# A change to a kernel

A Trainium2 kernel in raw Bass. Each change is traced through the code before it is run; then its result is given, and at the end why.

## The inputs

From the reference program:

~~~python
D_MODEL = 1024
BATCH = 1
SEQ = 512
DEPTH = 1
CHUNK = 64
Q_BLOCK = 128
EPS = 1e-6
H_M = 4
W_M = D_MODEL // 2
DH_M = W_M // H_M
CONV_K = 4
H_F = 8
W_F = D_MODEL // 2
DH_F = W_F // H_F
D_FF = (8 * D_MODEL + 3 * 256 - 1) // (3 * 256) * 256
IN_SIZES = (W_M, W_M, W_M, W_M, H_M, H_M, W_F, W_F, W_F, H_F, D_MODEL, D_MODEL)
N_IN = sum(IN_SIZES)
MF_OFF = 4 * W_M + H_M
FF_OFF = 4 * W_M + 2 * H_M + 3 * W_F
kernel_name = "hybrid_mlstm_fox_block"
_drawn_inputs = setup_inputs
def setup_inputs(seed: int = 0) -> dict:
    key = jax.random.key(seed)
    ks = jax.random.split(key, 16)
    def dense(k, shape, fan_in):
        return jax.random.normal(k, shape, jnp.float32) * fan_in ** -0.5
    def gain(k, shape):
        return 1.0 + 0.02 * jax.random.normal(k, shape, jnp.float32)
    x = jax.random.normal(ks[0], (BATCH, SEQ, D_MODEL), jnp.float32)
    norm1_g = gain(ks[1], (DEPTH, D_MODEL))
    w_in = dense(ks[2], (DEPTH, D_MODEL, N_IN), D_MODEL)
    b_in = 0.02 * jax.random.normal(ks[3], (DEPTH, N_IN), jnp.float32)
    b_in = b_in.at[:, MF_OFF:MF_OFF + H_M].add(jnp.linspace(3.0, 6.0, H_M))
    b_in = b_in.at[:, FF_OFF:FF_OFF + H_F].add(jnp.linspace(2.0, 6.0, H_F))
    conv_w = dense(ks[4], (DEPTH, CONV_K, 2 * W_M), CONV_K)
    conv_b = 0.02 * jax.random.normal(ks[5], (DEPTH, 2 * W_M), jnp.float32)
    mlstm_norm_g = gain(ks[6], (DEPTH, W_M))
    w_br_mlstm = dense(ks[7], (DEPTH, W_M, D_MODEL), W_M)
    w_br_fox = dense(ks[8], (DEPTH, W_F, D_MODEL), W_F)
    w_out = dense(ks[9], (DEPTH, D_MODEL, D_MODEL), D_MODEL)
    norm2_g = gain(ks[10], (DEPTH, D_MODEL))
    w_gate = dense(ks[11], (DEPTH, D_MODEL, D_FF), D_MODEL)
    w_up = dense(ks[12], (DEPTH, D_MODEL, D_FF), D_MODEL)
    w_down = dense(ks[13], (DEPTH, D_FF, D_MODEL), D_FF)
    norm_f_g = gain(ks[14], (D_MODEL,))
    return {"x": x, "norm1_g": norm1_g, "w_in": w_in, "b_in": b_in,
            "conv_w": conv_w, "conv_b": conv_b, "mlstm_norm_g": mlstm_norm_g,
            "w_br_mlstm": w_br_mlstm, "w_br_fox": w_br_fox, "w_out": w_out,
            "norm2_g": norm2_g, "w_gate": w_gate, "w_up": w_up, "w_down": w_down,
            "norm_f_g": norm_f_g}
def setup_inputs(seed=0):
    import zlib
    import numpy as np
    out = dict(_drawn_inputs(seed))
    spreads = {}
    factors = {'norm1_g': 4.34,
     'conv_b': 52.859,
     'mlstm_norm_g': 8.0,
     'norm2_g': 4.102,
     'norm_f_g': 8.235}
    for name, (base, spread) in spreads.items():
        noise = np.random.default_rng([zlib.crc32(name.encode()), seed]).standard_normal(out[name].shape)
        drawn = base * np.exp(spread * noise) if base else spread * noise
        out[name] = jnp.asarray(drawn.astype(out[name].dtype))
    for name, factor in factors.items():
        out[name] = (out[name] * factor).astype(out[name].dtype)
    return out
~~~

## The kernel

This version passes the check below. Parts that the changes do not touch are left out, as marked.

~~~python
import numpy as np
import concourse.bass as bass
from concourse import mybir
from contextlib import ExitStack
F32 = mybir.dt.float32
F32R = mybir.dt.float32r
BF16 = mybir.dt.bfloat16
ACT = mybir.ActivationFunctionType
ALU = mybir.AluOpType
AX = mybir.AxisListType
P = 128
D = 1024
SEQ = 512
ROWS = SEQ // P
KD = D // P
HALF = D // 2
H_M, H_F = 4, 8
W_M = W_F = D // 2
DH_M, DH_F = W_M // H_M, W_F // H_F
KB = W_M // P
CONV_K = 4
D_FF = 2816
F_BLOCKS = D_FF // P
EPS = 1e-6
LANES = H_M + H_F
# ... lines 26 to 37 left out
RING = 4
STAGES = 2
AHEAD = 2
GRAN = 1024
def block_kernel(nc, x, norm1_g, w_in, b_in, conv_w, conv_b, mlstm_norm_g, w_br_mlstm,
# ... lines 43 to 46 left out
    w_g, w_u, w_d = w_gate[0], w_up[0], w_down[0]
# ... lines 48 to 50 left out
    slots, granules = [], []
    def slot(views, loads):
        for view in views:
            granules.append((len(slots), view))
        slots.append((len(granules), loads))
    def whole(n):
        return lambda st: st.rearrange("p (k c) -> p k c", k=n)
    def column_slot(w, col):
        src = w[:, col:col + 2 * P].rearrange("(k p) c -> p k c", p=P)
        views = [lambda st, j=j: whole(KD)(st)[:, :, j * P:(j + 1) * P] for j in range(2)]
        if not slots:
            half = KD // 2
            slot(views, [(lambda st, n=n: views[0](st)[:, n * half:(n + 1) * half, :], src[:, n * half:(n + 1) * half, 0:P])
                         for n in range(2)] + [(views[1], src[:, :, P:2 * P])])
        else:
            slot(views, [(whole(KD), src)])
    def row_slot(w, block, col):
        src = w[block * P:(block + 4) * P, col:col + HALF].rearrange("(k p) c -> p k c", p=P)
        slot([lambda st, j=j: whole(4)(st)[:, 2 * j:2 * j + 2, :] for j in range(2)],
             [(whole(4), src)])
# ... lines 71 to 77 left out
    G_GATE = len(granules)
# ... lines 79 to 89 left out
    for i in range(4):
        column_slot(w_in, C_FQK + 2 * P * i)
    G_MO = len(granules)
    for i in range(2):
        column_slot(w_in, C_MO + 2 * P * i)
    G_BR = len(granules)
    for i in range(4):
        column_slot(w_in, C_GM + 2 * P * i)
        column_slot(w_in, C_GF + 2 * P * i)
        slot([lambda st, j=j: whole(KD)(st)[:, :, j * P:(j + 1) * P] for j in range(2)],
             [(lambda st, n=n: whole(KD)(st)[:, n * KB:(n + 1) * KB, :],
               w[:, 2 * P * i:2 * P * (i + 1)].rearrange("(k p) c -> p k c", p=P))
              for n, w in enumerate((w_bm, w_bf))])
    G_OUT = len(granules)
    S_OUT = len(slots)
    for half in range(2):
# ... lines 106 to 114 stand in the diff
    for i in range(0, 2 * D_GRAN, 2):
        slot([lambda st, j=j: whole(4)(st)[:, 2 * j:2 * j + 2, :] for j in range(2)],
             [(lambda st, j=j: whole(4)(st)[:, 2 * j:2 * j + 2, :],
               w_d[f * P:(f + 2) * P, half * HALF:(half + 1) * HALF]
               .rearrange("(k p) c -> p k c", p=P))
              for j, (half, f) in enumerate(down[i:i + 2])])
    N_GRAN = len(granules)
    ctx = ExitStack()
    with ctx:
        base = (nc.sbuf_base + 31) // 32 * 32
        def at(name, shape, dtype, offset):
            return nc.alloc_sbuf_tensor_at(name, shape, dtype, offset=base + offset)
        K = 1024
# ... lines 128 to 132 left out
        B = A + 16896
        hT_hi = at("hT_hi", [P, KD, SEQ], F32R, B)
        hT_lo = at("hT_lo", [P, KD, SEQ], F32R, B + 16 * K)
        C = B + 32 * K
        stage = [at(f"stage{i}", [P, 2 * GRAN], F32, C + 8 * K * i) for i in range(STAGES)]
        C += 8 * K * STAGES
        w_hi = [at(f"w_hi{i}", [P, GRAN], F32R, C + 8 * K * i) for i in range(RING)]
        w_lo = [at(f"w_lo{i}", [P, GRAN], F32R, C + 8 * K * i + 4 * K) for i in range(RING)]
        G = C + 8 * K * RING
# ... lines 142 to 144 left out
        W = G + 8 * K
        work = [at(f"work{i}", [P, SEQ], F32, W + 2 * K * i) for i in range(6)]
        square_out = at("square_out", [P, D], F32, W + 8 * K)
        pT = at("pT", [P, 2, SEQ], F32, W)
        R = W + 12 * K
# ... lines 150 to 163 left out
        z_pad = at("z_pad", [P, CONV_K - 1 + SEQ], F32, R + 64 * K)
        gain_row = at("gain_row", [P, HALF], F32, R + 32 * K)
        N_E = sum(SEQ - P * j for j in range(ROWS))
        decay = [at(f"decay{i}", [P, N_E], F32, R + 56 * K + 5 * K * i) for i in range(2)]
        rows_both = at("rows_both", [P, 10 * P], F32R, R + 72 * K)
        m_both = at("m_both", [P, SEQ], F32R, R + 77 * K)
        m_rows = work[0]
        probs = [at(f"probs{i}", [P, SEQ], F32, R + 80 * K + 2 * K * i) for i in range(4)]
        mo_half_tanh = at("mo_half_tanh", [P, SEQ], F32, R + 70 * K)
        stab_masked = [at(f"stab_masked{i}", [P, SEQ], F32, R + 82 * K + 2 * K * i) for i in range(2)]
        vec_raw = at("vec_raw", [N_VEC, P], F32, R + 82 * K)
        upper = at("upper", [P, P], F32, R + 86 * K)
        ones = at("ones", [P, P], F32, R + 86 * K + 512)
        mixT_hi = at("mixT_hi", [P, KD, SEQ], F32R, R)
# ... lines 178 to 185 stand in the diff
            n = int(np.prod(shape[1:])) * (2 if dtype == BF16 else 4)
            t = at(name, shape, dtype, small_at[0])
            small_at[0] += (n + 31) // 32 * 32
            assert base + small_at[0] <= nc.sbuf_usable_end, small_at[0]
            return t
        ident = small("ident", [P, P])
        ident_b = small("ident_b", [P, P], BF16)
# ... lines 193 to 203 left out
        before = small("before", [P, ROWS, H_M])
# ... lines 205 to 218 left out
        psum = [ctx.enter_context(nc.psum_tensor(f"bank{i}", [P, 512], F32)) for i in range(8)]
        def sem(name):
            return ctx.enter_context(nc.semaphore(name))
        x_in = [sem(f"x_in{r}") for r in range(ROWS)]
        gain1_in, vec_in, gbias_in, vbias_in = (sem(n) for n in ("gain1_in", "vec_in", "gbias_in", "vbias_in"))
        first_in = [sem(f"first_in{n}") for n in range(2)]
        first_hi, first_lo = sem("first_hi"), sem("first_lo")
        gained, last_half = sem("gained"), sem("last_half")
        gain_spread = sem("gain_spread")
        gain2_in, gain3_in, xagain_in = sem("gain2_in"), sem("gain3_in"), sem("xagain_in")
        stage_in = [sem(f"stage_in{i}") for i in range(STAGES)]
        hi_split, lo_split, used = sem("hi_split"), sem("lo_split"), sem("granule_used")
        consts = sem("consts")
        vec_T, vec_ready = sem("vec_T"), sem("vec_ready")
        norm = [{n: sem(f"{n}_{i}") for n in ("squared", "summed", "rstd_ready", "xn_ready", "xn_T",
                                              "hT_hi_ready", "hT_lo_ready")} for i in range(3)]
        z_padded, conv_tap, conv_tanh, qk_ready = (sem(n) for n in ("z_padded", "conv_tap", "conv_tanh", "qk_ready"))
        v_ready, v_ones = sem("v_ready"), sem("v_ones")
        qk_hi_ready, qk_lo_ready = sem("qk_hi_ready"), sem("qk_lo_ready")
        fq_ready, fk_ready, mo_tanh, o_ready = (sem(n) for n in ("fq_ready", "fk_ready", "mo_tanh", "o_ready"))
        gate_rows_ready, gates_T, gates_ready = sem("gate_rows_ready"), sem("gates_T"), sem("gates_ready")
        gate_abs, gate_exp, gate_ln, log_f_ready = (sem(n) for n in ("gate_abs", "gate_exp", "gate_ln", "log_f_ready"))
        cum_done, frame_step, frame_T = sem("cum_done"), sem("frame_step"), sem("frame_T")
        rows_hi_ready, rows_lo_ready, rows_low_half = sem("rows_hi_ready"), sem("rows_lo_ready"), sem("rows_low_half")
        before_copied, m_scan, m_hi_ready, m_lo_ready = (sem(n) for n in ("before_copied", "m_scan", "m_hi_ready", "m_lo_ready"))
        m_columns, m_step, floor_ready = (sem(n) for n in ("m_columns", "m_step", "floor_ready"))
        m_spread, s_m, decay_exp, m_masked, weighted = (sem(n) for n in ("m_spread", "s_m", "decay_exp", "m_masked", "weighted"))
        num_m, den_step, h_m, h_squared, h_mean, h_rstd, y_m = (sem(n) for n in ("num_m", "den_step", "h_m", "h_squared", "h_mean", "h_rstd", "y_m"))
        y_mT, y_m32, ymT_hi_ready, ymT_lo_ready = (sem(n) for n in ("y_mT", "y_m32", "ymT_hi_ready", "ymT_lo_ready"))
        logits, fox_max, fox_exp, fox_norm, fox_T, fox_pv = (sem(n) for n in ("logits", "fox_max", "fox_exp", "fox_norm", "fox_T", "fox_pv"))
        fox_PT = [sem("fox_PT_high"), sem("fox_PT_low")]
        yfT_hi_ready, yfT_lo_ready = sem("yfT_hi_ready"), sem("yfT_lo_ready")
# ... lines 251 to 256 stand in the diff
            return i * (i + 1) // 2 + j
        def decay_at(j):
            return sum(SEQ - P * n for n in range(j))
        def wait_stage(eng, g):
            s = granules[g][0]
# ... lines 262 to 272 stand in the diff
        def half_keys(tile, q, low):
            blocks = tile[:, :, 0:(q + 1) * P].rearrange("p h (j t) -> p h j t", t=P)
            return blocks[:, :, :, low * HALF_ARRAY:(low + 1) * HALF_ARRAY]
        def half_rows(bank, q):
            return bank[:, 0:2 * (q + 1) * HALF_ARRAY].rearrange("p (h j t) -> p h j t", h=2, t=HALF_ARRAY)
        def normed(hT, bank, i, r, half):
            if i == 1:
                lo = r * P + half * HALF_ARRAY
                return (hT[:, :, lo:lo + HALF_ARRAY], psum[bank][:, :].rearrange("p (k c) -> p k c", k=KD))
            return (hT[:, 4 * half:4 * half + 4, r * P:(r + 1) * P], psum[bank][:, :].rearrange("p (k c) -> p k c", k=4))
        @block.sync
        def _(sp):
            def load_slot(s):
                for n, (view, src) in enumerate(slots[s][1]):
                    landed = first_in[n] if s == 0 and n < 2 else stage_in[s % STAGES]
                    sp.dma_start(view(stage[s % STAGES][:, :]), src).then_inc(landed, 16)
# ... lines 289 to 328 left out
        def _(pool):
# ... lines 330 to 389 left out
            for i in range(H_M + 1):
# ... lines 391 to 397 left out
                if i < H_M:
# ... lines 399 to 402 left out
                    pool.tensor_tensor(work[2][:, :], work[h % 2][:, :], work[h % 2][:, :],
                                       ALU.mult).then_inc(h_squared, 1)
# ... lines 405 to 408 left out
        def _(act):
            def square(i, src, r, halves):
                for half in halves:
# ... lines 412 to 414 left out
                    act.activation(square_out[:, 0:HALF], src[:, r, half * HALF:(half + 1) * HALF], ACT.Square,
                                   scale=D ** -0.5, accum_out=square_sum[:, r, half:half + 1]).then_inc(norm[i]["squared"], 1)
                    count_squares[i] += 1
            count_squares = [0, 0, 0]
            def take_hT_hi(i, r, halves=(0, 1)):
                for half in halves:
                    act.wait_ge(norm[i]["xn_T"], 2 * r + half + 1)
                    bank = norm_bank(i, r, half)
                    hi, rows = normed(hT_hi, bank, i, r, half)
                    act.activation(hi, rows, ACT.Copy).then_inc(norm[i]["hT_hi_ready"], 1)
# ... lines 425 to 434 stand in the diff
            def square_row(r):
                act.wait_ge(x_in[r], 16)
                if r:
                    act.wait_ge(norm[0]["squared"], r)
                act.activation(square_out[:, :], x_nat[:, r, :], ACT.Square, scale=D ** -0.5,
                               accum_out=square_sum[:, r, 0:1]).then_inc(norm[0]["squared"], 1)
# ... lines 441 to 443 left out
            for n, done in enumerate((first_hi, hi_split)):
                k = slice(n * KD // 2, (n + 1) * KD // 2)
                act.wait_ge(first_in[n], 16)
                act.activation(ring(w_hi, 0)[:, k, :], staged(0)[:, k, :], ACT.Copy).then_inc(done, 1)
# ... lines 448 to 583 left out
            for c in range(4):
                for n in range(6):
# ... lines 586 to 589 left out
                    act.wait_ge(used, g + 1)
# ... lines 591 to 593 left out
                    else:
                        b = 2 * c + n - 4
                        act.wait_ge(mix_step, 3 * b + 3)
                        act.activation(mixT_hi[:, b, :], mix_sum[b % 2][:, :], ACT.Copy, scale=0.5).then_inc(mix_hi_ready, 1)
            for n in range(6):
                split_hi(G_OUT + AHEAD + n)
# ... lines 600 to 602 left out
            for r in range(ROWS):
                if r == ROWS - 1:
                    for n in range(2):
                        split_hi(G_FFN + n)
                act.wait_ge(x1_ready, ROWS + r + 1)
                square(1, x1, r, (1,))
                if r >= 1:
# ... lines 610 to 634 stand in the diff
                        square(2, x1, r, (0,))
            for n in range(AHEAD):
                split_hi(N_GRAN - AHEAD + n)
            for r in range(ROWS):
                act.wait_ge(x2_ready, ROWS + r + 1)
                square(2, x1, r, (1,))
            act.wait_ge(gained, 2)
            act.wait_ge(norm[2]["rstd_ready"], ROWS)
            act.activation(x1[:, ROWS - 1, HALF:D], work[1][:, :], ACT.Copy,
                           scale=rstd[:, ROWS - 1:ROWS]).then_inc(last_half, 1)
        @block.vector
        def _(dve):
            def mean_of_squares(i, r, n_squares):
                dve.wait_ge(norm[i]["squared"], n_squares)
                dve.scalar_tensor_tensor(out=mean_sq[:, r:r + 1], in0=square_sum[:, r, 0:1], scalar=EPS,
                                         in1=square_sum[:, r, 1:2], op0=ALU.add, op1=ALU.add).then_inc(norm[i]["summed"], 1)
            def normalise(i, src, r, gain, dst):
                dve.wait_ge(norm[i]["rstd_ready"], r + 1)
                dve.scalar_tensor_tensor(out=dst, in0=src[:, r, :], scalar=rstd[:, r:r + 1], in1=gain[:, :],
                                         op0=ALU.mult, op1=ALU.mult).then_inc(norm[i]["xn_ready"], 1)
            def take_hT_lo(i, r, halves=(0, 1)):
                for half in halves:
                    dve.wait_ge(norm[i]["hT_hi_ready"], lo_count(i, r, half))
                    bank = norm_bank(i, r, half)
                    hi, rows = normed(hT_hi, bank, i, r, half)
                    lo, _ = normed(hT_lo, bank, i, r, half)
                    dve.tensor_tensor(lo, rows, hi.bitcast(F32), ALU.subtract).then_inc(norm[i]["hT_lo_ready"], 1)
            def split_lo(g):
                if g >= N_GRAN:
                    return
                dve.wait_ge(hi_split, g + 1)
                if g == 1:
                    dve.wait_ge(lo_split, 1)
                if g == G_GATE:
                    n = LANES + H_M
# ... lines 670 to 676 stand in the diff
                if r >= 2:
                    dve.wait_ge(norm[0]["xn_T"], 2 * (r - 1))
                for half in range(2):
                    cols = slice(half * HALF, (half + 1) * HALF)
                    dve.wait_ge(gain_spread, half + 1)
                    dve.scalar_tensor_tensor(out=xn[r % 2][:, cols], in0=x_nat[:, r, cols], scalar=rstd[:, r:r + 1],
                                             in1=psum[GAIN_BANKS[half]][:, :], op0=ALU.mult,
                                             op1=ALU.mult).then_inc(norm[0]["xn_ready"], 1)
# ... lines 685 to 689 left out
            split_lo(1)
# ... lines 691 to 698 left out
            dve.tensor_scalar(vec_half[:, :], psum[0][:, 0:N_VEC], 0.5, None, ALU.mult).then_inc(vec_ready, 1)
# ... lines 700 to 705 left out
            for g in range(G_MO):
# ... lines 707 to 745 left out
                if g == G_MV:
# ... lines 747 to 750 left out
                    def step(ins):
# ... lines 752 to 966 left out
            for c in range(4):
                for n in range(6):
                    if c or n >= 4:
                        split_lo(G_BR + 6 * c + n + AHEAD)
                    if n >= 4:
# ... lines 972 to 988 left out
                        dve.scalar_tensor_tensor(out=mixT_lo[:, b, :], in0=s[:, :], scalar=0.5,
                                                 in1=mixT_hi[:, b, :].bitcast(F32), op0=ALU.mult,
                                                 op1=ALU.subtract).then_inc(mix_lo_ready, 1)
            for n in range(6):
                if n == 4:
                    dve.wait_ge(used, G_OUT + 4)
                    dve.wait_ge(xagain_in, 16)
                split_lo(G_OUT + AHEAD + n)
            for r in range(ROWS):
                dve.tensor_tensor(x1[:, r, 0:HALF], x1[:, r, 0:HALF], psum[4 + r][:, :], ALU.add).then_inc(x1_ready, 1)
            dve.wait_ge(gain2_in, 16)
            for r in range(ROWS):
                if r == ROWS - 1:
                    for n in range(2):
                        split_lo(G_FFN + n)
                    dve.wait_ge(used, G_OUT + 8)
                else:
                    dve.wait_ge(row_out, r + 1)
                dve.tensor_tensor(x1[:, r, HALF:D], x1[:, r, HALF:D], psum[r][:, :], ALU.add).then_inc(x1_ready, 1)
                mean_of_squares(1, r, ROWS + r + 1)
                if r == ROWS - 1:
                    take_hT_lo(1, r - 1)
                if r >= 2:
                    dve.wait_ge(norm[1]["xn_T"], 2 * (r - 1))
                normalise(1, x1, r, gain_b, xn2[r % 2][:, :])
                if 1 <= r < ROWS - 1:
# ... lines 1015 to 1044 stand in the diff
                    for r in range(ROWS):
                        dve.tensor_tensor(x1[:, r, 0:HALF], x1[:, r, 0:HALF], psum[4 + r][:, :], ALU.add).then_inc(x2_ready, 1)
            for n in range(AHEAD):
                split_lo(N_GRAN - AHEAD + n)
            dve.wait_ge(gain3_in, 16)
            for r in range(ROWS - 1):
                dve.wait_ge(row_down, r + 1)
                dve.tensor_tensor(x1[:, r, HALF:D], x1[:, r, HALF:D], psum[r][:, :], ALU.add).then_inc(x2_ready, 1)
# ... lines 1053 to 1055 left out
            dve.tensor_tensor(work[0][:, :], x1[:, r, 0:HALF], gain_a[:, 0:HALF], ALU.mult).then_inc(gained, 1)
            dve.wait_ge(used, N_GRAN)
            dve.tensor_tensor(x1[:, r, HALF:D], x1[:, r, HALF:D], psum[r][:, :], ALU.add).then_inc(x2_ready, 1)
            dve.wait_ge(x2_ready, 2 * ROWS)
            dve.tensor_tensor(work[1][:, :], x1[:, r, HALF:D], gain_a[:, HALF:D], ALU.mult).then_inc(gained, 1)
# ... lines 1061 to 1063 left out
            dve.tensor_scalar(x1[:, r, 0:HALF], work[0][:, :], rstd[:, r:r + 1], None, ALU.mult).then_inc(norm[2]["xn_ready"], 1)
        @block.tensor
        def _(pe):
            freed = {}
            def take(bank, by):
                if bank in freed:
                    pe.wait_ge(*freed[bank])
                freed[bank] = by
            def three(o, a_hi, a_lo, b_hi, b_lo, first, last):
                pe.matmul(o, a_hi, b_hi, start=first, stop=False)
                pe.matmul(o, a_hi, b_lo, start=False, stop=False)
                return pe.matmul(o, a_lo, b_hi, start=False, stop=last)
# ... lines 1076 to 1089 left out
            def transpose_rows(i, tiles):
                def one(r):
                    if i:
                        pe.wait_ge(norm[i]["xn_ready"], r + 1)
                    for half in range(2):
                        if i == 0:
                            pe.wait_ge(norm[0]["xn_ready"], 2 * r + half + 1)
                        bank = norm_bank(i, r, half)
                        take(bank, (norm[i]["hT_lo_ready"], lo_count(i, r, half)))
                        for k in range(4):
                            c = (4 * half + k) * P
                            last = pe.transpose(psum[bank][:, k * P:(k + 1) * P], tiles[r % 2][:, c:c + P], ident[:, :])
                        last.then_inc(norm[i]["xn_T"], 1)
                return one
            def columns(g, bank, by, src_hi, src_lo, k0=0, n=KD, last_of_granule=True, times=slice(0, SEQ), halves_of=None):
                if times.start == 0:
                    take(bank, by)
                wh, wl = ring(w_hi, g), ring(w_lo, g)
                if g == G_GATE:
                    if halves_of is not None:
                        pe.wait_ge(norm[halves_of]["hT_lo_ready"], 4)
                    for k in range(n):
                        pe.matmul(psum[bank][:, times], wh[:, k, :], src_hi[:, k, times], start=k == 0, stop=False)
                        last = pe.matmul(psum[bank][:, times], wh[:, k, :], src_lo[:, k, times], start=False,
# ... lines 1114 to 1117 left out
                for k in range(n):
# ... lines 1119 to 1122 left out
                    last = three(psum[bank][:, times], wh[:, k0 + k, :], wl[:, k0 + k, :], src_hi[:, k, times],
# ... lines 1124 to 1126 left out
            def z_columns(g, bank, by):
                pe.wait_ge(lo_split, g + 1)
                columns(g, bank, by, hT_hi, hT_lo)
            def z_first_rows(i, g, bank, by):
                pe.wait_ge(*((lo_split, g + 1) if g else (first_lo, 1)))
                pe.wait_ge(norm[i]["hT_lo_ready"], 4 if i else 2)
                columns(g, bank, by, hT_hi, hT_lo, last_of_granule=False, times=slice(0, SEQ // 2),
                        halves_of=None if i else 0)
            def z_last_rows(i, g, bank):
                pe.wait_ge(norm[i]["hT_lo_ready"], 2 * ROWS)
                columns(g, bank, None, hT_hi, hT_lo, times=slice(SEQ // 2, SEQ))
            def row_product(g, bank, r, src_hi, src_lo, k0, first, last):
                wh, wl = ring(w_hi, g), ring(w_lo, g)
# ... lines 1140 to 1159 left out
            first = [(0, qk_bank(0), (z_padded, 1)), (1, qk_bank(1), (z_padded, 2)), (G_GATE, 1, (gate_rows_ready, 2))]
# ... lines 1161 to 1171 left out
            for g, b in qk_block.items():
# ... lines 1173 to 1176 left out
                if b == 1:
                    pe.wait_ge(gate_rows_ready, 2)
                    take(1, (frame_step, FRAME_STEPS))
                    for j in range(ROWS):
                        last = pe.transpose(psum[1][:, 16 * j:16 * j + 16], gate_rows[0:16, j * P:(j + 1) * P], ident[0:16, 0:16])
# ... lines 1182 to 1187 left out
            def keys_as_rows():
                pe.wait_ge(frame_step, FRAME_STEPS)
                for n, (a, z) in enumerate(ROW_CHUNKS):
# ... lines 1191 to 1195 left out
                    for m in range(a, z):
                        q = next(i for i in range(ROWS) if pair(i, i) >= m)
                        last = pe.transpose(psum[5 + n][0:LANES, (m - a) * P:(m - a + 1) * P],
                                            frame[:, ROWS * q + m - pair(q, 0), :], ident[:, :])
                    last.then_inc(frame_T, 1)
            def stabiliser_columns():
                pe.wait_ge(m_scan, ROWS)
                take(M_COLUMNS_BANK, (m_step, 1))
                for q in range(ROWS):
                    last = pe.matmul(psum[M_COLUMNS_BANK][:, q * H_M:(q + 1) * H_M], m_rows[0:H_M, q * P:(q + 1) * P],
                                     ident[0:H_M, 0:H_M], start=True, stop=True)
                last.then_inc(m_columns, 1)
            for n, g0 in enumerate((G_MV, G_FV)):
                for d in range(4):
                    pe.wait_ge(lo_split, g0 + d + 1)
                    for r in range(ROWS):
                        if d == 0:
                            take(V_BANKS[n][r], (v_ready, ROWS * n + r + 1))
                        last = row_product(g0 + d, V_BANKS[n][r], r, hT_hi, hT_lo, 2 * d, d == 0, d == 3)
# ... lines 1215 to 1221 left out
            def mlstm_scores(h):
# ... lines 1223 to 1228 left out
                for j in range(ROWS):
# ... lines 1230 to 1232 left out
                    rows, times = slice(j * P, (j + 1) * P), slice(j * P, SEQ)
                    three(psum[4 + min(j, 2)][:, o:o + SEQ - j * P], k_hi[:, h, rows], k_lo[:, h, rows],
                          q_hi[:, h, times], q_lo[:, h, times], True, True).then_inc(s_m, 1)
            def mlstm_values(h):
# ... lines 1237 to 1239 left out
                for q in range(ROWS):
# ... lines 1241 to 1243 left out
                    for j in range(q + 1):
                        o = decay_at(j) + (q - j) * P
                        last = pe.matmul(psum[q // 2][:, (q % 2) * (DH_M + 1):(q % 2 + 1) * (DH_M + 1)],
# ... lines 1247 to 1249 left out
            def mlstm_transpose(h):
                pe.wait_ge(y_m, h + 1)
                take(head_T_bank(h), (y_m32, h + 1))
                for q in range(ROWS):
                    last = pe.transpose(psum[head_T_bank(h)][:, q * P:(q + 1) * P], work[3][:, q * P:(q + 1) * P], ident[:, :])
# ... lines 1255 to 1292 left out
            def fox_values(v):
# ... lines 1294 to 1300 left out
                for j in range(q + 1):
                    for h2 in range(2):
                        c = (2 * hp + h2) * DH_F
                        last = pe.matmul(psum[FOX_Y][h2 * DH_F:(h2 + 1) * DH_F, q * P:(q + 1) * P],
# ... lines 1305 to 1307 left out
            def mo_columns(b, k0, k1):
# ... lines 1309 to 1312 left out
                for k in range(k0, k1):
                    last = three(psum[3][:, :], ring(w_hi, g)[:, k, :], ring(w_lo, g)[:, k, :], hT_hi[:, k, :],
# ... lines 1315 to 1328 left out
            def gate_piece(i):
# ... lines 1330 to 1334 left out
                last = three(psum[7][:, :], ring(w_hi, g)[:, k, :], ring(w_lo, g)[:, k, :], hT_hi[:, k, :], hT_lo[:, k, :],
# ... lines 1336 to 1353 left out
            for c in range(4):
# ... lines 1355 to 1359 left out
                for j in range(2):
                    g, b = G_BR + 6 * c + 4 + j, 2 * c + j
                    pe.wait_ge(lo_split, g + 1)
# ... lines 1363 to 1368 left out
            for d in range(4):
                pe.wait_ge(lo_split, G_OUT + d + 1)
                pe.wait_ge(mix_lo_ready, 2 * d + 2)
                for r in range(ROWS):
                    last = row_product(G_OUT + d, 4 + r, r, mixT_hi, mixT_lo, 2 * d, d == 0, d == 3)
                last.then_inc(used, 1)
            one = transpose_halves(xn2)
            for r in range(ROWS):
                take(r, (x1_ready, ROWS + r + 1))
                for d in range(4):
                    if r == 0:
                        pe.wait_ge(lo_split, G_OUT + 4 + d + 1)
                    last = row_product(G_OUT + 4 + d, r, r, mixT_hi, mixT_lo, 2 * d, d == 0, d == 3)
                    if r == ROWS - 1:
                        last.then_inc(used, 1)
                if r < ROWS - 1:
# ... lines 1385 to 1401 stand in the diff
                    take(bank0 + r, (x2_ready, ROWS * half + r + 1))
                n_shared = D_GRAN - half * RING
                for d in range(n_shared):
                    g = G_DOWN + half * D_GRAN + d
                    pe.wait_ge(lo_split, g + 1)
                    pe.wait_ge(aT_lo_ready, 2 * d + 2)
                    for r in range(ROWS):
                        last = row_product(g, bank0 + r, r, aT_hi, aT_lo, 2 * d, d == 0, d == D_GRAN - 1)
                    last.then_inc(used, 1)
            for r in range(ROWS):
                for d in range(D_GRAN - RING, D_GRAN):
                    g = G_DOWN + D_GRAN + d
                    if r == 0:
                        pe.wait_ge(lo_split, g + 1)
                    last = row_product(g, r, r, aT_hi, aT_lo, 2 * d, False, d == D_GRAN - 1)
                    if r == ROWS - 1:
                        last.then_inc(used, 1)
                if r < ROWS - 1:
                    last.then_inc(row_down, 1)
# ... lines 1421 to 1423 left out
N_CONSTS = 20
N_FIRST_CONSTS = 4
FRAME_STEPS = 10
WARM_UP = (6, 2, 2)
GAIN_BANKS = (6, 7)
ROW_CHUNKS = ((0, 3), (3, 6), (6, 10))
BEFORE_AT = 3 * P
# ... lines 1431 to 1436 stand in the diff
GATE_BANKS = (6, 4, 5, 7)
YM_BANKS, YF_BANKS = (2, 3), (0, 1)
V_BANKS = ((2, 3, 0, 4), (5, 6, 7, 1))
def norm_bank(i, r, half):
    return 2 * r + half if i == 0 else 4 + (2 * r + half) % 4
def lo_count(i, r, half):
    return 2 * half + r + 1 if i == 0 and r < 2 else 2 * r + half + 1
# ... lines 1444 to 1456 left out
def kernel(**inputs):
# ... lines 1458 to 1461 left out
    for name in _INS:
        a = np.ascontiguousarray(inputs[name])
        arrays[f"in_{name}"] = a
        args.append(nc.dram_tensor(f"in_{name}", a.shape, mybir.dt.from_np(a.dtype), kind="ExternalInput").ap())
# ... lines 1466 to 1469 left out
~~~

## The check

Each version is built for the chip and then run in the instruction-level simulator with its race detector on. The run must end, and the outputs must be finite and agree with the reference within bounds. A version can fail by a data race, a semaphore race, a deadlock, NaN or inf, wrong values, a read of memory that it has not written, or a refusal by the build. The simulator fills memory that was never written with NaN and refuses most reads of bytes that still belong to an earlier tile.

## Change 1, to the kernel above

~~~diff
--- before.py
+++ after.py
@@ -106,9 +106,18 @@
         for i in range(2):
             row_slot(w_o, 4 * i, half * HALF)
     G_FFN = len(granules)
+    ffn_first, combos = [], {}
     for i in range(F_BLOCKS // 2):
+        ffn_first.append(len(granules))
         column_slot(w_g, 2 * P * i)
-        column_slot(w_u, 2 * P * i)
+        if i in SEVEN:
+            g = len(granules)
+            combos[g + 1], combos[g + 2] = 0, 1
+            src = w_u[:, 2 * P * i:2 * P * (i + 1)].rearrange("(k p) c -> p k c", p=P)
+            slot([lambda st: whole(KD)(st)[:, :, 0:P], None, None, lambda st: whole(KD)(st)[:, KD // 2:, P:2 * P]],
+                 [(whole(KD), src)])
+        else:
+            column_slot(w_u, 2 * P * i)
     G_DOWN = len(granules)
     D_GRAN = F_BLOCKS // 2
     down = [(half, 2 * d) for half in range(2) for d in range(D_GRAN)]
@@ -178,8 +187,16 @@
         mixT_lo = at("mixT_lo", [P, KD, SEQ], F32R, R + 16 * K)
         mix_sum = [at(f"mix_sum{i}", [P, SEQ], F32, R + 72 * K + 2 * K * i) for i in range(2)]
         xn2 = [at(f"xn2{i}", [P, D], F32, R + 40 * K + 4 * K * i) for i in range(2)]
-        aT_hi = at("aT_hi", [P, F_BLOCKS, SEQ], F32R, R)
-        aT_lo = at("aT_lo", [P, F_BLOCKS, SEQ], F32R, R + 44 * K)
+        aT = at("aT", [P, F_BLOCKS, SEQ], F32, R)
+        aT_lo = at("aT_lo", [P, F_BLOCKS, SEQ], F32R, R)
+        aT_hi = at("aT_hi", [P, F_BLOCKS, SEQ], F32R, R + 44 * K)
+        t_hi = [at(f"t_hi{i}", [P, KD // 2, SEQ // 2], F32R, R + 44 * K + 8 * K * i) for i in range(4)]
+        t_lo = [at(f"t_lo{i}", [P, KD // 2, SEQ // 2], F32R, R + 48 * K + 8 * K * i) for i in range(4)]
+        t_sum = [at(f"t_sum{i}", [P, KD // 2, SEQ // 2], F32, R + 76 * K + 4 * K * i) for i in range(3)]
+        parts = at("parts", [P, 4, SEQ // 2], F32, R + 84 * K)
+        quarters = at("quarters", [P, 4, SEQ // 2], F32, W + 8 * K)
+        y_pair = at("y_pair", [P, 2, SEQ], F32, W + 4 * K)
+        s_sum = [at(f"s_sum{i}", [P, KD, P], F32, R + 76 * K + 4 * K * i) for i in range(2)]
         S = R + 88 * K
         small_at = [S]
         def small(name, shape, dtype=F32):
@@ -251,6 +268,8 @@
         gate_tanh, mix_step, mix_hi_ready, mix_lo_ready = (sem(n) for n in ("gate_tanh", "mix_step", "mix_hi_ready", "mix_lo_ready"))
         row_out, x1_ready = sem("row_out"), sem("x1_ready")
         ffn_tanh, ffn_step, aT_hi_ready, aT_lo_ready = (sem(n) for n in ("ffn_tanh", "ffn_step", "aT_hi_ready", "aT_lo_ready"))
+        t_step, t_hi_ready, t_lo_ready, s_step = (sem(n) for n in ("t_step", "t_hi_ready", "t_lo_ready", "s_step"))
+        kept, up_step = sem("kept"), sem("up_step")
         row_down, x2_ready, stored = sem("row_down"), sem("x2_ready"), sem("stored")
         block = ctx.enter_context(nc.Block())
         def pair(i, j):
@@ -262,11 +281,23 @@
             n = sum(len(slots[i][1]) for i in range(s % STAGES, s + 1, STAGES))
             eng.wait_ge(stage_in[s % STAGES], 16 * (n - 2 if s % STAGES == 0 else n))
         def staged(g):
+            if g in combos:
+                return s_sum[combos[g]][:, :, :]
             s, view = granules[g]
             return view(stage[s % STAGES][:, :])
         def ring(tiles, g):
             n = granules_shape(g)
             return tiles[g % RING][:, :].rearrange("p (k c) -> p k c", k=n)
+        def ring_part(tiles, g):
+            if g >= 3 and g - 1 in combos and g not in combos:
+                return ring(tiles, g)[:, KD // 2:, :]
+            return ring(tiles, g)
+        def ffn_pair(g):
+            return max(p for p, first in enumerate(ffn_first) if first <= g)
+        def ffn_ahead(g):
+            return g + AHEAD + 1 if g + AHEAD + 1 < G_DOWN + AHEAD else N_GRAN
+        low_k, high_k = slice(0, KD // 2), slice(KD // 2, KD)
+        low_t, high_t = slice(0, SEQ // 2), slice(SEQ // 2, SEQ)
         def granules_shape(g):
             rows = (G_MV <= g < G_FQK) or (G_OUT <= g < G_FFN) or g >= G_DOWN
             return 2 if rows else KD
@@ -425,10 +456,14 @@
             def split_hi(g):
                 if g >= N_GRAN:
                     return
-                wait_stage(act, g)
+                if g in combos:
+                    i = SEVEN.index(ffn_pair(g))
+                    act.wait_ge(s_step, 4 * i + 2 + 2 * combos[g])
+                else:
+                    wait_stage(act, g)
                 if g >= RING:
                     act.wait_ge(used, g - RING + 1)
-                act.activation(ring(w_hi, g), staged(g), ACT.Copy).then_inc(hi_split, 1)
+                act.activation(ring_part(w_hi, g), staged(g), ACT.Copy).then_inc(hi_split, 1)
             for half in range(2):
                 act.dma_start(gain_row[half * HALF_ARRAY:half * HALF_ARRAY + 1, :],
                               norm1_g[half * HALF:(half + 1) * HALF].rearrange("(a n) -> a n", a=1)).then_inc(gain1_in, 16)
@@ -610,25 +645,51 @@
                     take_hT_hi(1, r - 1)
             split_hi(G_FFN + 2)
             take_hT_hi(1, ROWS - 1)
+            def ffn_tanh_of(p, n):
+                act.wait_ge(used, ffn_first[p] + n + 1)
+                if p >= 1:
+                    act.wait_ge(ffn_step, 4 * (p - 1) + n + 1)
+                else:
+                    act.wait_ge(mix_lo_ready, 8)
+                act.activation(work[n][:, :], psum[4 * (p % 2) + n][:, :], ACT.Tanh, scale=0.5).then_inc(ffn_tanh, 1)
+            def take_t_hi(m, n_steps):
+                act.wait_ge(t_step, n_steps)
+                act.activation(t_hi[m][:, :, :], t_sum[T_HOME[m]][:, :, :], ACT.Copy).then_inc(t_hi_ready, 1)
+            def take_aT_hi(f):
+                act.wait_ge(ffn_step, 4 * (f // 2) + 3 + f % 2)
+                act.activation(aT_hi[:, f, :], aT[:, f, :], ACT.Copy).then_inc(aT_hi_ready, 1)
             for p in range(F_BLOCKS // 2):
-                for n in range(4):
-                    g = G_FFN + 4 * p + n
-                    if g + AHEAD >= G_FFN + N_FIRST:
-                        split_hi(g + AHEAD)
-                    act.wait_ge(used, g + 1)
-                    if n < 2:
-                        f = 2 * p + n
-                        if p >= 1:
-                            act.wait_ge(ffn_step, 2 * (f - 2) + 1)
-                        else:
-                            act.wait_ge(mix_lo_ready, 8)
-                        act.activation(work[n][:, :], psum[4 * (p % 2) + n][:, :], ACT.Tanh, scale=0.5).then_inc(ffn_tanh, 1)
-                    else:
-                        f = 2 * p + n - 2
-                        act.wait_ge(ffn_step, 2 * f + 2)
-                        act.activation(aT_hi[:, f, :], work[2 + n - 2][:, :], ACT.Copy).then_inc(aT_hi_ready, 1)
+                g = ffn_first[p]
+                for n in range(2):
+                    split_hi(ffn_ahead(g + n))
+                    if p == F_BLOCKS // 2 - 1:
+                        act.wait_ge(used, g)
+                        for m in range(3):
+                            take_aT_hi(3 * n + m)
+                    ffn_tanh_of(p, n)
+                    if (p, n) in T_HI_AT:
+                        take_t_hi(*T_HI_AT[p, n])
+                if p in SEVEN:
+                    i = SEVEN.index(p)
+                    split_hi(ffn_ahead(g + 2))
+                    act.wait_ge(used, g + 3)
+                    if i >= 1:
+                        act.wait_ge(up_step, UP_STEPS * (i - 1) + 2)
+                    act.activation(parts[:, 0, :], psum[3][:, low_t], ACT.Copy).then_inc(kept, 1)
+                    for n in range(3, 6):
+                        split_hi(ffn_ahead(g + n))
+                else:
+                    for n in range(2, 4):
+                        split_hi(ffn_ahead(g + n))
+                        if p == F_BLOCKS // 2 - 1:
+                            for m in range(3):
+                                take_aT_hi(3 * n + m)
+                        if (p, n) in T_HI_AT:
+                            take_t_hi(*T_HI_AT[p, n])
             for n in range(2 * D_GRAN - RING):
                 split_hi(G_DOWN + n + AHEAD)
+                for f in range(SPLIT_F + 2 * n, min(SPLIT_F + 2 * n + 2, F_BLOCKS)):
+                    take_aT_hi(f)
                 if n == D_GRAN + 1:
                     for r in range(ROWS):
                         act.wait_ge(x2_ready, r + 1)
@@ -670,7 +731,7 @@
                     dve.tensor_tensor(ring(w_hi, g)[:, :, LO:LO + n], staged(g)[:, :, 0:n],
                                       ring(w_hi, g)[:, :, 0:n].bitcast(F32), ALU.subtract).then_inc(lo_split, 1)
                     return
-                dve.tensor_tensor(ring(w_lo, g), staged(g), ring(w_hi, g).bitcast(F32),
+                dve.tensor_tensor(ring_part(w_lo, g), staged(g), ring_part(w_hi, g).bitcast(F32),
                                   ALU.subtract).then_inc(lo_split, 1)
             def norm_rows(r):
                 dve.wait_ge(norm[0]["rstd_ready"], r + 1)
@@ -1015,30 +1076,110 @@
                     take_hT_lo(1, r - 1)
             split_lo(G_FFN + 2)
             take_hT_lo(1, ROWS - 1)
+            def gated(p, j):
+                dve.wait_ge(ffn_tanh, 2 * p + j + 1)
+                dve.scalar_tensor_tensor(out=work[2 + j][:, :], in0=work[j][:, :], scalar=1.0,
+                                         in1=psum[4 * (p % 2) + j][:, :], op0=ALU.add,
+                                         op1=ALU.mult).then_inc(ffn_step, 1)
+            def times_up(p, j):
+                dve.wait_ge(ffn_step, 4 * p + 2)
+                dve.scalar_tensor_tensor(out=aT[:, 2 * p + j, :], in0=work[2 + j][:, :], scalar=0.5,
+                                         in1=psum[4 * (p % 2) + 2 + j][:, :], op0=ALU.mult,
+                                         op1=ALU.mult).then_inc(ffn_step, 1)
+            def up_sums(i, step):
+                bank5, bank7 = (psum[b][:, :].rearrange("p (n t) -> p n t", n=2) for b in (6, 7))
+                out, a, b = ((quarters[:, 0, :], psum[2][:, low_t], parts[:, 0, :]),
+                             (parts[:, 1, :], psum[2][:, high_t], parts[:, 0, :]),
+                             (parts[:, 2:4, :], bank5, parts[:, 1:2, :].to_broadcast([P, 2, SEQ // 2])),
+                             (quarters[:, 3, :], psum[6][:, low_t], parts[:, 3, :]),
+                             (quarters[:, 1:3, :], bank7, parts[:, 2:4, :]))[step]
+                if step in (2, 3):
+                    dve.wait_ge(up_step, UP_STEPS * i + step)
+                dve.tensor_tensor(out, a, b, ALU.add).then_inc(up_step, 1)
+            def times_quarters(p, i):
+                dve.wait_ge(up_step, UP_STEPS * (i + 1))
+                dve.scalar_tensor_tensor(out=aT[:, 2 * p:2 * p + 2, :], in0=y_pair[:, :, :], scalar=0.5,
+                                         in1=quarters[:, :, :].rearrange("p (j n) t -> p j (n t)", j=2),
+                                         op0=ALU.mult, op1=ALU.mult).then_inc(ffn_step, 2)
+            def token_sums(step):
+                b12, b21, b22 = ((low_k, high_t), (high_k, low_t), (high_k, high_t))
+                out, a, b, op = ((0, (hT_hi, b22), (hT_lo, b22), ALU.add),
+                                 (1, (hT_hi, b12), (hT_lo, b12), ALU.add),
+                                 (2, 0, 1, ALU.subtract),
+                                 (1, 1, (hT_hi, (low_k, low_t)), ALU.subtract),
+                                 (1, 1, (hT_lo, (low_k, low_t)), ALU.subtract),
+                                 (0, 0, 1, ALU.subtract),
+                                 (2, (hT_hi, b21), 0, ALU.subtract),
+                                 (2, 2, (hT_lo, b21), ALU.add))[step]
+                def tile(a):
+                    return t_sum[a][:, :, :] if a in (0, 1, 2) else a[0][:, a[1][0], a[1][1]].bitcast(F32)
+                dve.wait_ge(*((t_step, step) if step else (norm[1]["hT_lo_ready"], 2 * ROWS)))
+                dve.tensor_tensor(t_sum[out][:, :, :], tile(a), tile(b), op).then_inc(t_step, 1)
+            def take_t_lo(m, count):
+                dve.wait_ge(t_hi_ready, count)
+                dve.tensor_tensor(t_lo[m][:, :, :], t_sum[T_HOME[m]][:, :, :], t_hi[m][:, :, :].bitcast(F32),
+                                  ALU.subtract).then_inc(t_lo_ready, 1)
+            def weight_sums(p):
+                i, g = SEVEN.index(p), ffn_first[p] + 2
+                dve.wait_ge(hi_split, g + 1)
+                st = whole(KD)(stage[granules[g][0] % STAGES][:, :])
+                a11, a12 = st[:, low_k, 0:P], st[:, high_k, 0:P]
+                a21, a22 = st[:, low_k, P:2 * P], st[:, high_k, P:2 * P]
+                s2, s1 = (s_sum[0][:, k, :] for k in (low_k, high_k))
+                s3, s4 = (s_sum[1][:, k, :] for k in (low_k, high_k))
+                dve.tensor_tensor(s1, a21, a22, ALU.add).then_inc(s_step, 1)
+                dve.wait_ge(s_step, 4 * i + 1)
+                dve.tensor_tensor(s2, s1, a11, ALU.subtract).then_inc(s_step, 1)
+                dve.tensor_tensor(s3, a11, a21, ALU.subtract).then_inc(s_step, 1)
+                dve.wait_ge(s_step, 4 * i + 2)
+                dve.tensor_tensor(s4, a12, s2, ALU.subtract).then_inc(s_step, 1)
+            def take_aT_lo(f):
+                dve.wait_ge(aT_hi_ready, f + 1)
+                dve.tensor_tensor(aT_lo[:, f, :], aT[:, f, :], aT_hi[:, f, :].bitcast(F32),
+                                  ALU.subtract).then_inc(aT_lo_ready, 1)
             for p in range(F_BLOCKS // 2):
-                for n in range(4):
-                    g = G_FFN + 4 * p + n
-                    if g + AHEAD >= G_FFN + N_FIRST:
-                        split_lo(g + AHEAD)
-                    if n >= 2:
-                        j, f = n - 2, 2 * p + n - 2
-                        y = work[2 + j]
-                        dve.wait_ge(used, g + 1)
-                        dve.wait_ge(ffn_tanh, f + 1)
-                        if f >= 2:
-                            dve.wait_ge(aT_lo_ready, f - 1)
-                        dve.scalar_tensor_tensor(out=y[:, :], in0=work[j][:, :], scalar=1.0,
-                                                 in1=psum[4 * (p % 2) + j][:, :], op0=ALU.add,
-                                                 op1=ALU.mult).then_inc(ffn_step, 1)
-                        dve.wait_ge(ffn_step, 2 * f + 1)
-                        dve.scalar_tensor_tensor(out=y[:, :], in0=y[:, :], scalar=0.5,
-                                                 in1=psum[4 * (p % 2) + n][:, :], op0=ALU.mult,
-                                                 op1=ALU.mult).then_inc(ffn_step, 1)
-                        dve.wait_ge(aT_hi_ready, f + 1)
-                        dve.tensor_tensor(aT_lo[:, f, :], y[:, :], aT_hi[:, f, :].bitcast(F32),
-                                          ALU.subtract).then_inc(aT_lo_ready, 1)
+                g = ffn_first[p]
+                if p in SEVEN:
+                    i = SEVEN.index(p)
+                    weight_sums(p)
+                    split_lo(ffn_ahead(g))
+                    split_lo(ffn_ahead(g + 1))
+                    gated(p, 0)
+                    gated(p, 1)
+                    split_lo(ffn_ahead(g + 2))
+                    split_lo(ffn_ahead(g + 3))
+                    dve.wait_ge(used, g + 4)
+                    dve.wait_ge(kept, i + 1)
+                    up_sums(i, 0)
+                    up_sums(i, 1)
+                    split_lo(ffn_ahead(g + 4))
+                    dve.wait_ge(used, g + 5)
+                    up_sums(i, 2)
+                    up_sums(i, 3)
+                    dve.wait_ge(used, g + 6)
+                    up_sums(i, 4)
+                    times_quarters(p, i)
+                    split_lo(ffn_ahead(g + 5))
+                else:
+                    for n in range(4):
+                        split_lo(ffn_ahead(g + n))
+                        if n == 2:
+                            gated(p, 0)
+                            gated(p, 1)
+                        if p == F_BLOCKS // 2 - 1:
+                            for m in range(3):
+                                take_aT_lo(3 * n + m)
+                        for step in T_STEPS_AT.get((p, n), ()):
+                            token_sums(step)
+                        if (p, n) in T_LO_AT:
+                            take_t_lo(*T_LO_AT[p, n])
+                        if n >= 2:
+                            dve.wait_ge(used, g + n + 1)
+                            times_up(p, n - 2)
             for n in range(2 * D_GRAN - RING):
                 split_lo(G_DOWN + n + AHEAD)
+                for f in range(SPLIT_F + 2 * n, min(SPLIT_F + 2 * n + 2, F_BLOCKS)):
+                    take_aT_lo(f)
                 if n == D_GRAN - 1:
                     dve.wait_ge(used, G_DOWN + D_GRAN)
                     dve.wait_ge(norm[1]["xn_ready"], ROWS)
@@ -1385,17 +1526,49 @@
                     last.then_inc(row_out, 1)
                 if r >= 1:
                     one(r - 1)
-            def ffn_bank(n):
-                p, i = n // 4, n % 4
-                return 4 * (p % 2) + i, (ffn_step, 2 * (2 * p + i % 2) + 1 + i // 2)
+            def ffn_bank(p, n):
+                return 4 * (p % 2) + n, (ffn_step, 4 * p + n + 1)
+            def seventh(bank, times, g, k0, b_hi, b_lo, done=None):
+                wh, wl = ring(w_hi, g), ring(w_lo, g)
+                for k in range(KD // 2):
+                    last = three(psum[bank][:, times], wh[:, k0 + k, :], wl[:, k0 + k, :], b_hi[:, k, :], b_lo[:, k, :],
+                                 k == 0, k == KD // 2 - 1)
+                if done is not None:
+                    last.then_inc(done, 1)
+            def up_in_seven(p):
+                i, g = SEVEN.index(p), ffn_first[p] + 2
+                h = {(m, n): (hT_hi[:, k, t], hT_lo[:, k, t]) for m, k in enumerate((low_k, high_k))
+                     for n, t in enumerate((low_t, high_t))}
+                t = [(t_hi[m][:, :, :], t_lo[m][:, :, :]) for m in range(4)]
+                half = KD // 2
+                take(3, (kept, i + 1))
+                take(2, (up_step, UP_STEPS * i + 2))
+                take(6, (up_step, UP_STEPS * i + 4))
+                take(7, (up_step, UP_STEPS * i + 5))
+                pe.wait_ge(lo_split, g + 1)
+                seventh(3, low_t, g, 0, *h[0, 0])
+                seventh(2, low_t, g, half, *h[1, 0], used)
+                pe.wait_ge(lo_split, g + 2)
+                if i == 0:
+                    pe.wait_ge(t_lo_ready, 4)
+                seventh(2, high_t, g + 1, 0, *t[1])
+                seventh(6, low_t, g + 1, half, *t[0], used)
+                pe.wait_ge(lo_split, g + 3)
+                seventh(6, high_t, g + 2, 0, *t[2])
+                seventh(7, low_t, g + 2, half, *h[1, 1], used)
+                pe.wait_ge(lo_split, g + 4)
+                seventh(7, high_t, g + 3, half, *t[3], used)
             for n in range(N_FIRST):
-                z_first_rows(1, G_FFN + n, *ffn_bank(n))
+                z_first_rows(1, G_FFN + n, *ffn_bank(0, n))
                 if n == 1:
                     one(ROWS - 1)
             for n in range(N_FIRST):
-                z_last_rows(1, G_FFN + n, ffn_bank(n)[0])
-            for n in range(N_FIRST, G_DOWN - G_FFN):
-                z_columns(G_FFN + n, *ffn_bank(n))
+                z_last_rows(1, G_FFN + n, ffn_bank(0, n)[0])
+            for p in range(F_BLOCKS // 2):
+                for n in range(N_FIRST if p == 0 else 0, 2 if p in SEVEN else 4):
+                    z_columns(ffn_first[p] + n, *ffn_bank(p, n))
+                if p in SEVEN:
+                    up_in_seven(p)
             for half in range(2):
                 bank0 = 4 - 4 * half
                 for r in range(ROWS):
@@ -1431,6 +1604,13 @@
 M_COLUMNS_BANK = 4
 N_FIRST = 3
 FOX_Y = 0
+SEVEN = range(2, 10)
+SPLIT_F = 12
+UP_STEPS = 5
+T_HOME = (1, 0, 2, 2)
+T_STEPS_AT = {(0, 0): (0, 1), (0, 1): (2,), (0, 2): (3,), (0, 3): (4,), (1, 0): (5,), (1, 1): (6,), (1, 2): (7,)}
+T_HI_AT = {(0, 2): (2, 3), (1, 0): (0, 5), (1, 1): (1, 6), (1, 2): (3, 8)}
+T_LO_AT = {(0, 3): (2, 1), (1, 0): (0, 2), (1, 1): (1, 3), (1, 3): (3, 4)}
 SPLIT_AT = (1, 2, 6, 10)
 TANH_AT = (2, 6, 10)
 FILL = (3, 2) + (2,) * 6 + (2, 2, 1, 2, 2, 1, 1, 1)
~~~

### Trace

1. Hunks in order.
- Slots: for pairs in `SEVEN` (2..9) the `w_u` slot makes four granules, two with view `None`, and `combos` marks those two.
- Memory: `aT`/`aT_lo` at R, `aT_hi` at R+44K; new `t_hi`, `t_lo`, `t_sum`, `parts`, `quarters`, `y_pair`, `s_sum`.
- Semaphores: `t_step`, `t_hi_ready`, `t_lo_ready`, `s_step`, `kept`, `up_step`.
- Helpers: `staged`, `ring_part`, `ffn_ahead` (lookahead 3).
- ScalarE: combo waits, tanh, T splits, delayed `aT_hi`, `parts[0]` copy.
- VectorE: weight and token sums, combination, delayed `aT_lo`.
- TensorE: seven products over banks 2, 3, 6, 7. Constants.

2. Granule numbers. For a seven pair with first granule g: gate g, g+1; a11/a12 g+2; combos g+3, g+4; a22 g+5. `ring_part` picks the upper half only for g+5, because g+4 is in `combos` and g+5 is not. Its view is [P,4,P], matching `ring(...)[:, KD // 2:, :]`. The product on g+5 uses only `k0=half`, so the stale lower half is never read. `staged` tests `combos` before calling a view, so `None` is never called.

3. Is the algebra right? Token steps: t_sum[0]=B22, t_sum[1]=B12, t_sum[2]=B22−B12; then t_sum[1]=B12−B11 (hi, then lo), t_sum[0]=B22−B12+B11, t_sum[2]=B21−t_sum[0]. With `T_HOME = (1, 0, 2, 2)`, t0=T1, t1=T2, t2=T3, t3=B21−T2. Weights: S1=a21+a22, S2=S1−a11, S3=a11−a21, S4=a12−S2. Products: bank 3 low a11·B11; bank 2 a12·B21 and S2·T2; bank 6 S1·T1 and S3·T3; bank 7 S4·B22 and a22·(B21−T2). `up_sums`: C11=P2+P1; U2=P6+P1; parts[2:4]=U2+{P5,P7}; C22=P5+parts[3]; {C12,C21}={P3,P4}+parts[2:4]. That is the Winograd form with T4's sign flipped and added. Quarters 0..3 are C11, C12, C21, C22, and `(j n)` puts them in two blocks. Values agree.

4. T overwrites. Step 6 rewrites t_sum[2] at (1,1). Its earlier readers are `take_t_hi(2,3)` at (0,2) and `take_t_lo(2,1)` at (0,3); the latter waits `t_hi_ready` 1, which covers the former, and step 6 waits `t_step` 6, raised by step 5 behind `take_t_lo(2,1)` on VectorE, which covers the latter. Step 5 rewrites t_sum[0] before t1 is taken, as wanted. Hi order 2, 0, 1, 3 gives counts 1..4, matching `T_LO_AT`. Each step after step 0 waits `t_step` at its own number, closing same-engine reads after writes.

5. Aliases at R+76K..88K. `s_sum` covers t_sum[0] and [1]; first written at p=2, after `take_t_lo` 0 and 1, whose waits imply ScalarE's reads are finished. `parts[:,0]` covers the start of t_sum[2] and is written by ScalarE after `used` g+3, before TensorE has waited for `t_lo_ready` 4. Could `take_t_lo(3,4)` still be reading? ScalarE has already issued `split_hi(g+3)`, which waits `s_step` 2. VectorE raises that in `weight_sums(2)`, behind `take_t_lo(3,4)` in its FIFO. Ordered.

6. Reuse of `s_sum`: `weight_sums(p+1)` waits `hi_split` for granule g+8, later on ScalarE than both combo copies; that hi split waits `used` g+5, which TensorE raises behind its wait for `lo_split` g+5, so the lo splits' reads are covered too. Within a pair, s2 waits 4i+1 and s4 waits 4i+2; combo 1 waits 4i+4. The stage holding `w_u` is read again by `split_lo(g+5)`. The slot tuple still records `len(granules)`, now including g+5; the loader's wait is in left-out lines.

7. PSUM. ScalarE reads bank 3 after `used` g+3, which the second product raises. VectorE reads bank 2 after g+4 (bank 2 high done, TensorE on 6), bank 6 after g+5 (TensorE on bank 7 high), bank 7 after g+6. Next round takes wait `kept` i+1 and `up_step` 5i+2, 5i+4, 5i+5; these are the last readers of banks 3, 2, 6 and 7. Coming from p=0 and p=1, banks 2, 3, 6, 7 wait `ffn_step` 3, 4, 7, 8, raised by `times_up`. Each half-bank group finishes before the other half starts, so clearing the written-bits harms nothing. Each `up_sums` instruction has one PSUM input.

8. Counts of `ffn_step`: ordinary pairs give gated, gated, up, up; seven pairs give 1+1+2. Always four per pair, so `4 * p + n + 1` holds. The increment of 2 comes from a compute instruction. The Trainium skill's Quick Reference lists compute semaphores as incrementing by 1, while the DMA rule speaks of 16. The page names no refusal of another amount, so this remains a residual doubt rather than a shown failure.

9. `y_pair` is work[2] and work[3]. `times_quarters` waits `up_step` 5(i+1), raised by an instruction queued after both `gated` calls; VectorE is strict FIFO, and its completion covers them. `quarters` is work[4..5] and `square_out`: ScalarE's last square of norm 1 precedes VectorE's norm chain, and the next square follows `x2_ready`. Ordered.

10. Deadlock, p=2 (g = first). ScalarE: split g+3 needs `s_step` 2, from VectorE after `hi_split` g+3, made at (1,3). Then tanh 0, split g+4, tanh 1, split g+5 (`used` g+2), then `used` g+3. VectorE: lo g+3, g+4, gated twice, lo g+5, lo g+6, then `used` g+4. TensorE's g+2 needs lo g+2 and the `ffn_step` counts of its banks; g+3 needs lo g+3 and `t_lo_ready` 4, already made. Split g+6 needs the gate stage, freed by lo g+1. Split g+8 needs the up stage, freed by lo g+5, already issued. It proceeds. At p=9 the splits reach g+8; at p=10 they start at g'+3 and `ffn_ahead` stops at G_DOWN+1, where the down loop resumes with G_DOWN+2.

11. Delayed splits. At p=10 ScalarE waits `used` g before writing `aT_hi` 0..11 over t tiles, so pair 9's products have finished. f=12..21 follow over n=0..4; f=16..21 cover `s_sum` and `parts`, guarded by `ffn_step` from VectorE. `aT_lo` is written in place over `aT` after `aT_hi_ready`, when both readers are accounted for. Down granule d=6 needs f=13, split at n=0; d=10 needs f=21 at n=4, without waiting on d itself. No cycle.

12. Earlier tenants: xn2[1] sits under t_hi[0] at R+44K; t_hi[0] follows `hT_lo_ready` 8, hence the last transpose. mixT lies under `aT`, whose first write follows `used` of FFN granules queued behind the output projection. Lines 150 to 163 are unseen, but the older aT pair covered the same 88K.

13. Weighing. Algebra, banks, counts and aliases close. Rounding growth from the sums is modest with hi/lo splitting. The riskiest access is `parts[:, 0, :]` over t_sum[2], closed by `act.wait_ge(s_step, 4 * i + 2 + 2 * combos[g])`. Doubt stays with the increment of 2, the `to_broadcast` operand and the unseen loader. Forecast: the version should pass.

Verdict before the run: it passes the check (chance of passing: 84 in 100).

### Result

The version read memory that it had not written, or went out of bounds.

~~~text
RuntimeError: Attempt to read data for sbuf tensor y_pair_129 (id: 86) accessed memory that's potentially conflicting with
  - work2_70 (line 135, 
~~~

## Trying a fix

The message says that a read through `y_pair` touched bytes that the simulator still counts as belonging to `work2`; its text is cut after "line 135,". `y_pair` lies at `W + 4 * K` and spans 4 KiB, exactly `work[2]` and `work[3]`. `gated` writes `work[2 + j]`, and nothing printed writes `y_pair`. At pair 2, the first in `SEVEN`, `times_quarters` reads `y_pair[:, :, :]`. The order is sound, but the owner is wrong, and the new `in0=y_pair[:, :, :]` sets it off. A repair has to write the values under the name that reads them. Sending the output of `gated` and the input of `times_up` through `y_pair[:, j, :]` does so and keeps the single product over two blocks. The other new aliases (`s_sum`, `parts`, `quarters`, `t_sum`) are written and read under their own names.

~~~diff
--- before.py
+++ after.py
@@ -1079,10 +1079,10 @@
             def gated(p, j):
                 dve.wait_ge(ffn_tanh, 2 * p + j + 1)
-                dve.scalar_tensor_tensor(out=work[2 + j][:, :], in0=work[j][:, :], scalar=1.0,
+                dve.scalar_tensor_tensor(out=y_pair[:, j, :], in0=work[j][:, :], scalar=1.0,
                                          in1=psum[4 * (p % 2) + j][:, :], op0=ALU.add,
                                          op1=ALU.mult).then_inc(ffn_step, 1)
             def times_up(p, j):
                 dve.wait_ge(ffn_step, 4 * p + 2)
-                dve.scalar_tensor_tensor(out=aT[:, 2 * p + j, :], in0=work[2 + j][:, :], scalar=0.5,
+                dve.scalar_tensor_tensor(out=aT[:, 2 * p + j, :], in0=y_pair[:, j, :], scalar=0.5,
                                          in1=psum[4 * (p % 2) + 2 + j][:, :], op0=ALU.mult,
                                          op1=ALU.mult).then_inc(ffn_step, 1)
~~~

Every read of the gated value, in ordinary and seven pairs alike, now uses the tensor that wrote it, at the same addresses and with the same waits and counts. `work[0]` and `work[1]` keep their own names. No space is added. The remaining risk is a second fault behind the first: the in-place `aT_lo` over `aT`, the late `aT_hi` writes over the T tiles, or the down projection, none of which had run yet. Chance of passing: 83 in 100.

The patched version failed with a data race.

~~~text
RaceCondition: Single-core race (core 0)
WRITE(y_pair_129) without proper synchronization with prior op READ(y_pair_129) which is DVE instruction #585, but this WRITE is only synchronized with DVE instructions through #584.
Prior Instruction I-2787 : DVE TensorScalarPtr out=[dt.float32@aT_113_set+9216:[[11264, 128], [1, 1024]]] in=[dt.float32@y_pair_129_set:[[1024, 128], [1, 1024]], 0.5, dt.float32@quarters_128_set:[[1024, 128], [1, 1024]]] op0=AluOpType.mult reverse0=False op1=AluOpType.mult reverse1=False apply_transpose=False is_tensor_scalar_addr=False is_scalar_tensor_tensor=True is_tensor_tensor_scan=False negate_second_output=False  update:S[ffn_step]+=2
[cut]
~~~

### A second try, on top of the first

The ownership fault is gone; a race that it hid now shows. The prior READ, instruction #585, is `times_quarters`: offset 9216 in `aT` is 18 blocks of 512, so it is pair 9. The message is cut after it, but the only later write of `y_pair` is `gated(10, 0)`, synchronised only through #584. In pairs 3 to 9 the waits on `s_step` in `weight_sums` cover the preceding pair's last read. Pair 10 is ordinary and past the token sums. Its `ffn_tanh` 21 rests on `ffn_step` 37, and `take_aT_hi` 0 to 5 on lower counts, while `times_quarters(9, 7)` brings the count to 40. The change dropped the old wait on `aT_lo_ready`, which guarded this reuse. `gated` has to wait for `4 * p`, the full count of all earlier pairs.

~~~diff
--- before.py
+++ after.py
@@ -1079,4 +1079,6 @@
             def gated(p, j):
                 dve.wait_ge(ffn_tanh, 2 * p + j + 1)
+                if p:
+                    dve.wait_ge(ffn_step, 4 * p)
                 dve.scalar_tensor_tensor(out=y_pair[:, j, :], in0=work[j][:, :], scalar=1.0,
                                          in1=psum[4 * (p % 2) + j][:, :], op0=ALU.add,
~~~

Every pair raises `ffn_step` by four, so `4 * p` is reached exactly when the earlier pair's last reader of `y_pair` has finished. That reader stands earlier in the same queue, so the wait cannot deadlock. At pair 10 it waits for 40. The run had reached pair 10, so the sums and combinations are free of reported faults up to there. Untried are the rest of the late `aT_hi` splits over old tiles, the down projection and the final values. Chance of passing: 85 in 100.

The patched version passed the check.

The pass confirms both faults and clears the late splits and the down projection; it was not run on a chip. Renaming keeps addresses and only settles ownership, while the wait adds the order that the detector asks for. Ten VectorE instructions already stand in the queue between `times_quarters(9, 7)` and `gated(10, 0)`, so the run does not show that a chip would have met this race. By the printed waits only pair 10 lacked it, so pairs 1 to 9 gain nothing and `gated(p, 1)` repeats it. "the only later write of `y_pair` is `gated(10, 0)`" is false: `gated(10, 1)` also writes it.

## Why change 1 failed

The check, as stated, refuses a read of bytes that still belong to an earlier tile, and the first message shows that bytes written as `work2` do not count as written for `y_pair`, though the address is the same. Before the change `y = work[2 + j]` was written and read under one name.

Its race detector also wants an overwrite by a VectorE instruction ordered after an earlier VectorE instruction's read by a wait or an explicit drain, though both are on one engine. `dve.wait_ge(aT_lo_ready, f - 1)` gave that before the change: it covered the last read of the block two before.

On a chip the address and layout match. Several VectorE instructions lie between `gated` and the read, and the Trainium skill's page "VectorE: DVE Perf Modes" gives one intervening operation as enough to remove a stale same-engine read in its measurements. To that read only the checker objects.

The trace in hindsight. Step 9 met the exact place: "`y_pair` is work[2] and work[3]". It then tested only order, assuming that matching addresses make the read valid. Asking which line writes under the name `y_pair` would have settled the failure before the run.

Its order argument was one-sided too. It covered the read after `gated`, resting on the strict FIFO, but not the next pair's overwrite after the read. Following that to the change from pair 9 to pair 10, where `weight_sums` is no longer called, shows the missing wait.

Step 5 handled aliases where each new name is written before it is read. Step 13 ranked `parts[:, 0, :]` as the riskiest access and left `y_pair` out, so its claim that the aliases close was false. The doubts of steps 8 and 13, the increment of 2 and the `to_broadcast` operand, stand unchanged in the patched version, so neither fails this check.

To carry over. When a change lays a second tensor name over bytes already in use, check for each read, under either name, that the latest write of its bytes was made under that same name; for most reads an ordered write under the other name at the same address does not satisfy this simulator. Then find the wait or the explicit drain that orders each overwrite after the last read, also in the pair that follows a change of branch.
